# A change to a kernel

A Trainium2 kernel in raw Bass. Each change is traced through the code before it is run; then its result is given, and at the end why.

## The inputs

From the reference program:

~~~python
D_MODEL = 1024
BATCH = 1
SEQ = 512
DEPTH = 1
D_RNN = 1280
N_RNN_BLOCKS = 10
RNN_BLOCK = D_RNN // N_RNN_BLOCKS
RNN_CONV_WIDTH = 4
LRU_C = 8.0
N_HEADS = 8
HEAD_DIM = 128
D_ATTN = N_HEADS * HEAD_DIM
Q_BLOCK = 128
D_FF = 3 * D_MODEL
FFN_CONV_WIDTH = 3
RMS_EPS = 1e-6
SPLIT_SIZES = (D_RNN, D_RNN, D_ATTN, D_ATTN, D_ATTN, N_HEADS, 2 * D_MODEL)
D_IN = sum(SPLIT_SIZES)
N_MOD = 6
kernel_name = "hybrid_rglru_fox_convffn_adaln"
_drawn_inputs = setup_inputs
def setup_inputs(seed: int = 0) -> dict:
    key = jax.random.key(seed)
    ks = iter(jax.random.split(key, 40))
    nrm = lambda shape, s: jax.random.normal(next(ks), shape, jnp.float32) * s
    L = DEPTH
    a0 = jax.random.uniform(next(ks), (L, D_RNN), jnp.float32, 0.9, 0.999)
    return {
        "x": nrm((BATCH, SEQ, D_MODEL), 1.0),
        "c": nrm((BATCH, D_MODEL), 1.0),
        "w_ada": nrm((L, D_MODEL, N_MOD * D_MODEL), D_MODEL ** -0.5),
        "b_ada": nrm((L, N_MOD * D_MODEL), 0.01),
        "g_norm1": 1.0 + nrm((L, D_MODEL), 0.02),
        "w_in": nrm((L, D_MODEL, D_IN), D_MODEL ** -0.5),
        "w_rnn_conv": nrm((L, RNN_CONV_WIDTH, D_RNN), RNN_CONV_WIDTH ** -0.5),
        "b_rnn_conv": nrm((L, D_RNN), 0.01),
        "w_lru_a": nrm((L, N_RNN_BLOCKS, RNN_BLOCK, RNN_BLOCK), RNN_BLOCK ** -0.5),
        "b_lru_a": nrm((L, D_RNN), 0.01),
        "w_lru_i": nrm((L, N_RNN_BLOCKS, RNN_BLOCK, RNN_BLOCK), RNN_BLOCK ** -0.5),
        "b_lru_i": nrm((L, D_RNN), 0.01),
        "lru_lambda": jnp.log(a0) - jnp.log1p(-a0),
        "b_fgate": 3.0 + nrm((L, N_HEADS), 0.1),
        "w_proj_rnn": nrm((L, D_RNN, D_MODEL), D_RNN ** -0.5),
        "w_proj_attn": nrm((L, D_ATTN, D_MODEL), D_ATTN ** -0.5),
        "w_out": nrm((L, D_MODEL, D_MODEL), D_MODEL ** -0.5),
        "g_norm2": 1.0 + nrm((L, D_MODEL), 0.02),
        "w_ffn_up": nrm((L, D_MODEL, 2 * D_FF), D_MODEL ** -0.5),
        "w_ffn_conv": nrm((L, FFN_CONV_WIDTH, D_FF), FFN_CONV_WIDTH ** -0.5),
        "b_ffn_conv": nrm((L, D_FF), 0.01),
        "w_ffn_down": nrm((L, D_FF, D_MODEL), D_FF ** -0.5),
        "w_ada_final": nrm((D_MODEL, 2 * D_MODEL), D_MODEL ** -0.5),
        "b_ada_final": nrm((2 * D_MODEL,), 0.01),
        "g_final": 1.0 + nrm((D_MODEL,), 0.02),
    }
def setup_inputs(seed=0):
    import zlib
    import numpy as np
    out = dict(_drawn_inputs(seed))
    spreads = {}
    factors = {'b_ada': 3.691,
     'g_norm1': 5.088,
     'b_rnn_conv': 8.0,
     'b_lru_a': 35.389,
     'b_lru_i': 31.582,
     'b_fgate': 64.0,
     'g_norm2': 4.952,
     'b_ffn_conv': 37.322,
     'b_ada_final': 5.46,
     'g_final': 9.714}
    for name, (base, spread) in spreads.items():
        noise = np.random.default_rng([zlib.crc32(name.encode()), seed]).standard_normal(out[name].shape)
        drawn = base * np.exp(spread * noise) if base else spread * noise
        out[name] = __import__('jax').numpy.asarray(drawn.astype(out[name].dtype))
    for name, factor in factors.items():
        out[name] = (out[name] * factor).astype(out[name].dtype)
    return out
~~~

## The kernel

This version passes the check below. Parts that the changes do not touch are left out, as marked.

~~~python
import concourse.bass as bass
from concourse import mybir
from contextlib import ExitStack
FP32 = mybir.dt.float32
F32R = mybir.dt.float32r
BF16 = mybir.dt.bfloat16
ACT = mybir.ActivationFunctionType
ALU = mybir.AluOpType
AX_X = mybir.AxisListType.X
ds = bass.ds
P = 128
T = 512
NB = T // P
D = 1024
KD = D // P
DR = 1280
NR = DR // P
H = 8
DFF = 3 * D
NF = DFF // P
EPS = 1e-6
# ... lines 22 to 25 left out
COL_XR, COL_GR = 0, DR
# ... lines 27 to 31 left out
C_RNN = 0
C_MIX = C_RNN + NR
C_ATT = C_MIX + 2 * KD
C_PRA = C_ATT + 4 * H // 2
C_OUT = C_PRA + KD // 2
# ... lines 37 to 55 stand in the diff
                 out):
    ctx = ExitStack()
    with ctx:
        def sem(name):
            return ctx.enter_context(nc.semaphore(name))
# ... lines 61 to 63 left out
        def at(name, kb, shape, dtype=FP32):
            return nc.alloc_sbuf_tensor_at(name, shape, dtype, offset=base + int(kb * KB))
        HI, LO = 0, 1
# ... lines 67 to 69 left out
        yrnn = at("yrnn", 80, [P, 2, NR, T], F32R)
        qk = at("qk", 80, [P, 2, 2, 2, T], F32R)
        sig_a = at("sig_a", 96, [P, KD, T])
# ... lines 73 to 79 stand in the diff
        rg = at("rg", 120, [P, 2, T])
# ... lines 81 to 85 left out
        xc = at("xc", 144, [P, 2, T])
# ... lines 87 to 96 stand in the diff
        prob = at("prob", 178, [P, 2, 1280])
# ... lines 98 to 103 left out
        cv = at("cv", 144, [P, 2, T])
# ... lines 105 to 111 stand in the diff
        fl1 = at("fl1", 194, [H, T])
# ... lines 113 to 125 stand in the diff
        bfg = at("bfg", 204.125, [H, 1])
# ... lines 127 to 133 stand in the diff
        ss2, rs2 = cols(40, NB), cols(44, NB)
        ms3, rs3 = cols(48, NB), cols(52, NB)
# ... lines 136 to 149 stand in the diff
        w_pr_v = w_proj_rnn[0].rearrange("(k p) n -> p k n", p=P)
# ... lines 151 to 154 left out
        w_la_v = w_lru_a[0].rearrange("n c d -> c n d")
        w_li_v = w_lru_i[0].rearrange("n c d -> c n d")
        x_v = x[0].rearrange("(b p) d -> p b d", p=P)
        out_v = out[0].rearrange("(b p) d -> p b d", p=P)
        vec_loaded = sem("vec_loaded")
# ... lines 160 to 173 stand in the diff
        w_used = sem("w_used")
        tile0 = sem("tile0")
# ... lines 176 to 181 stand in the diff
        lam_exp = sem("lam_exp")
        ms1_sum = sem("ms1_sum")
# ... lines 184 to 199 stand in the diff
        fl_mm = sem("fl_mm")
# ... lines 201 to 236 left out
        mb_mul = sem("mb_mul")
# ... lines 238 to 246 stand in the diff
        x1n_mm = sem("x1n_mm")
# ... lines 248 to 256 left out
        h2_lo = sem("h2_lo")
# ... lines 258 to 271 left out
        o_add = sem("o_add")
# ... lines 273 to 279 left out
        def wait_from(eng, s, value):
            if not isinstance(value, int) or value > 0:
                eng.wait_ge(s, value)
# ... lines 283 to 291 left out
        def _(sp):
            def load(c0, i, src, k, n, stride=2):
                s = c0 % 2
                sp.wait_ge(w_lo, c0 + 1 + stride * i)
                sp.dma_start(wraw[:, s, 0:k * n].rearrange("p (k n) -> p k n", k=k), src)\
# ... lines 297 to 318 stand in the diff
                load(C_MIX + 2, j, cols_of(w_pr_v, P * j, P), NR, P)
                load(C_MIX + 3, j, cols_of(w_in_v, COL_MR + 2 * P + P * j, P), KD, P)
                load_ada(4 + j, cols_of(w_ada_v, 4 * T + T * j, T))
            load(C_MIX + 14, 0, cols_of(w_pr_v, 6 * P, P), NR, P)
            load(C_MIX + 15, 0, cols_of(w_pr_v, 7 * P, P), NR, P)
            def load_nF(i4):
                row = nF_dram.rearrange("(a h) t -> a (h t)", a=1)[:, ds(i4 * (T // 2), 2 * T)]
# ... lines 326 to 342 left out
            for cc in range(4):
                load(C_PRA + cc, 0, cols_of(w_pa_v, 256 * cc, 256), KD, 256)
                if cc == 1:
                    sp.wait_ge(pv_mm, H)
                    sp.wait_ge(xT_stored, 16)
                    sp.dma_start(x1T[:, :, :], xT_dram).then_inc(xT_loaded, 16)
# ... lines 349 to 354 left out
            for idx in range(10, 12):
                load_up(idx - 9)
                load_ada(idx, cols_of(w_ada_v, T * idx, T))
            with sp.Fori(3, 7) as i:
                load_up(i)
# ... lines 360 to 371 stand in the diff
                load(C_DOWN + 1, i, rows_of[:, 2:4], 2, D)
            for b in range(NB):
                for half in range(2):
                    if b == NB - 1 and half == 1:
                        sp.wait_ge(o_last, 1)
                    else:
                        sp.wait_ge(o_add, 2 * b + half + 1)
                    cs = slice(T * half, T * half + T)
                    sp.dma_start(out_v[:, b, cs], o_nat[:, b, cs]).then_inc(out_stored, 16)
            sp.wait_ge(out_stored, 16 * 2 * NB)
        @block.gpsimd
        def _(pool):
# ... lines 384 to 391 left out
            pool.tensor_copy(identb[:, :], ident[:, :]).then_inc(consts, 1)
            pool.memset(ones[:, :], 1.0).then_inc(consts, 1)
            pool.memset(onesrow[:, :], 1.0).then_inc(consts, 1)
            with pool.Fori(0, NR // 2) as i:
                for t in range(2):
                    pool.wait_ge(sig_done, 4 * i + t + 1)
                    pool.wait_ge(conv_tap, 6 * i + 3 * t + 3)
                    pool.tensor_tensor(ig[:, t], ig[:, t], xc[:, t], ALU.mult).then_inc(ix_done, 1)
                for t in range(2):
                    pool.wait_ge(gelu_done, 2 * i + t + 1)
                    pool.wait_ge(scan_done, 2 * i + t + 1)
                    pool.tensor_tensor(gl[:, t], gl[:, t], th[:, t], ALU.mult).then_inc(y_done, 1)
# ... lines 404 to 410 stand in the diff
                s = c0 % 2
                ae.wait_ge(w_loaded[s], landed(c0, i, stride))
                ae.wait_ge(w_used, c0 + 1 + stride * i)
                ae.activation(wsplit[:, s, HI, 0:n], wraw[:, s, 0:n], ACT.Copy).then_inc(w_hi, 1)
            def rows(a, r0, src, n):
# ... lines 416 to 424 stand in the diff
            rows(1, V_BA - V_ROWS_A, as_rows(b_lru_a[0]), NR)
# ... lines 426 to 459 stand in the diff
                if t == 0:
                    ae.wait_ge(tile0, first(C_RNN, i))
                else:
                    ae.wait_ge(w_used, whole(C_RNN, i))
                ae.activation(xc[:, t], ps[:, t, :], ACT.Identity,
                              scale=vec[:, ds(V_CW + 3 * NR + t + 2 * i, 1)],
                              bias=vec[:, ds(V_CB + t + 2 * i, 1)]).then_inc(conv0, 1)
            def lru_high(i):
                ae.wait_ge(lru_loaded, 32 + 32 * i)
# ... lines 469 to 472 left out
            def gates_first(i):
# ... lines 474 to 481 left out
                for t in range(2):
                    ae.activation(ig[:, t], ps[:, 6 + t, :], ACT.Sigmoid,
                                  bias=vec[:, ds(V_BI + t + 2 * i, 1)]).then_inc(sig_done, 1)
                for t in range(2):
                    ae.activation(rg[:, t], ps[:, 4 + t, :], ACT.Sigmoid,
                                  bias=vec[:, ds(V_BA + t + 2 * i, 1)]).then_inc(sig_done, 1)
            def gates_exp(i, pair=(0, 1)):
                for t in pair:
                    ae.wait_ge(sig_done, 4 * i + 3 + t)
                    for dst, col, fn in ((av, sp_m8, ACT.Exp), (ev, sp_m16, ACT.Exp), (th, sp_p8, ACT.Tanh)):
                        ae.activation(dst[:, t], rg[:, t], fn, scale=col[:, ds(2 * i + t, 1)])\
                          .then_inc(exp_done, 1)
            def gates_sqrt(i):
                for t in range(2):
# ... lines 496 to 503 stand in the diff
                    gates_exp(i - 1)
                conv_first(i, 1)
                hi(C_RNN + 2, i)
# ... lines 507 to 623 left out
            for cc in range(4):
                hi(C_OUT + 1 + cc)
                for t in range(2):
# ... lines 627 to 629 left out
                    ae.activation(sq2[:, t], x1T[:, jt], ACT.Square).then_inc(sq_done, 1)
# ... lines 631 to 633 left out
            ae.activation(rs2, ss2, ACT.Sqrt).then_inc(ms2_sqrt, 1)
            hi(C_UP + 1)
            for k in range(KD):
                ae.wait_ge(h2_tmp, k + 1)
# ... lines 638 to 643 stand in the diff
                    n = 2 * (c0 - C_DOWN) + u
                    ae.wait_ge(act_done, n + 1 + 4 * i)
                    ae.activation(act_s[:, 2 * (c0 % 2) + u, HI], act[:, n + 4 * i], ACT.Copy)\
                      .then_inc(act_hi, 1)
            def up_step(i, following, weights=True):
                if weights:
                    hi(C_UP + 1, i)
                for t in range(2):
# ... lines 652 to 656 left out
                    ae.activation(cv[:, t], ps[:, t, :], ACT.Identity,
                                  scale=vec[:, ds(V_FW + 2 * NF + t + 2 * i, 1)],
                                  bias=vec[:, ds(V_FB + t + 2 * i, 1)]).then_inc(fconv0, 1)
# ... lines 660 to 672 left out
            for b in range(NB):
                for half in range(2):
                    n = 2 * b + half
                    ae.wait_ge(x2_add, n + 1)
                    ae.activation(sqe[:, b, half], x2[:, b, T * half:T * half + T], ACT.Square,
                                  accum_out=ss3[:, n:n + 1]).then_inc(ms3_sum, 1)
                ae.wait_ge(ms3_mean, 2 * b + 2)
                ae.activation(rs3[:, b:b + 1], ms3[:, b:b + 1], ACT.Sqrt).then_inc(ms3_sqrt, 1)
        @block.vector
        def _(ve):
            F = FP32
            def lo(c0, i=0, n=2048, stride=2):
                s = c0 % 2
                ve.wait_ge(w_hi, c0 + 1 + stride * i)
# ... lines 687 to 719 stand in the diff
                ins.then_inc(lam_step, 1)
                n += 1
                ve.wait_ge(lam_step, n)
            ve.wait_ge(lam_exp, 1)
# ... lines 724 to 731 left out
            lam_do(ve.tensor_tensor(lam_p, lam_p, lam_t, ALU.mult))
            lam_do(ve.tensor_scalar(lam_u, lam, -1.0, 0.0, ALU.mult, ALU.max))
            lam_do(ve.tensor_tensor(lam_p, lam_p, lam_u, ALU.add))
# ... lines 735 to 772 stand in the diff
            def conv(i, t):
                ve.wait_ge(conv0, 2 * i + t + 1)
                for d in range(1, 4):
                    if d > 1:
                        ve.wait_ge(conv_tap, 6 * i + 3 * t + d - 1)
                    ve.scalar_tensor_tensor(xc[:, t, d:T], ps[:, t, 0:T - d],
                                            vec[:, ds(V_CW + (3 - d) * NR + t + 2 * i, 1)], xc[:, t, d:T],
                                            ALU.mult, ALU.add).then_inc(conv_tap, 1)
            def xr_split(i, t):
                wait_from(ve, gate_mm, 4 * i)
                ve.wait_ge(conv_tap, 6 * i + 3 * t + 3)
                ve.tensor_copy(xrs[:, t, HI], xc[:, t]).then_inc(xr_part, 1)
# ... lines 785 to 797 left out
            def recur(i, t):
                ve.wait_ge(sqrt_done, 2 * i + t + 1)
                ve.wait_ge(ix_done, 2 * i + t + 1)
                ve.tensor_tensor(ig[:, t], ev[:, t], ig[:, t], ALU.mult).then_inc(u_done, 1)
# ... lines 802 to 804 left out
            def y_split(i, t):
                ve.wait_ge(y_done, 2 * i + t + 1)
                ve.tensor_copy(yrnn[:, HI, 2 * i + t], gl[:, t]).then_inc(y_part, 1)
                ve.wait_ge(y_part, 4 * i + 2 * t + 1)
# ... lines 809 to 815 stand in the diff
                    decay(i - 1, 0)
# ... lines 817 to 821 left out
                if inner:
                    recur(i - 1, 0)
                    recur(i - 1, 1)
                    y_split(i - 1, 0)
# ... lines 826 to 831 stand in the diff
                ve.wait_ge(sigr_done, j + 1)
                ve.wait_ge(w_used, whole(c0, i))
                ve.tensor_tensor(merged_a[:, j], ps[:, 2 if c0 != C_MIX + 15 else 3, :], merged_a[:, j], ALU.mult)\
# ... lines 835 to 1026 left out
            def up_step(i, following, idx=None, weights=True):
                if weights:
                    lo(C_UP + 1, i)
                for t in range(2):
# ... lines 1031 to 1033 left out
                    for d in range(1, 3):
                        if d > 1:
                            ve.wait_ge(fconv_tap, 4 * i + 2 * t + d - 1)
                        ve.scalar_tensor_tensor(cv[:, t, d:T], ps[:, t, 0:T - d],
                                                vec[:, ds(V_FW + (2 - d) * NF + t + 2 * i, 1)],
                                                cv[:, t, d:T], ALU.mult, ALU.add).then_inc(fconv_tap, 1)
                following(i)
                for t in range(2):
# ... lines 1042 to 1045 left out
                        ve.wait_ge(w_used, whole(C_UP + 1, i))
# ... lines 1047 to 1065 stand in the diff
                down_lo(C_DOWN + 2, i)
            down_lo(C_END - 1)
            def gate_y(b):
                for half in range(2):
                    n, cs = 2 * b + half, slice(T * half, T * half + T)
                    ve.wait_ge(down_mm, n + 1)
                    ve.tensor_tensor(x2[:, b, cs], ps[:, n, :], bc[:, 0, cs], ALU.mult).then_inc(x2_mul, 1)
                for half in range(2):
# ... lines 1074 to 1080 stand in the diff
                    gate_y(b + 1)
                ve.wait_ge(ms3_sum, 2 * b + 2)
                ve.tensor_tensor(ms3[:, b:b + 1], ss3[:, 2 * b:2 * b + 1], ss3[:, 2 * b + 1:2 * b + 2], ALU.add)\
# ... lines 1084 to 1088 left out
                ve.reciprocal(rs3[:, b:b + 1], rs3[:, b:b + 1]).then_inc(rs3_done, 1)
# ... lines 1090 to 1099 stand in the diff
            def mm3(dst, lhs, rhs, start, stop):
                te.matmul(dst, lhs(LO), rhs(HI), start=start, stop=False)
                te.matmul(dst, lhs(HI), rhs(LO), start=False, stop=False)
# ... lines 1103 to 1107 left out
            def project(c0, x_, bank, t, n=256, kk=KD, ready=None):
                for k in range(kk):
                    if ready:
                        ready(k)
                    ins = mm3(ps[:, bank, :], w_tile(c0 % 2, k, t, n), features(x_, k), k == 0, k == kk - 1)
                return ins
            def project2(c0, x_, bank, ready):
                for k in range(KD):
                    ready(k)
                    for t in range(2):
                        ins = mm3(ps[:, bank + t, :], w_tile(c0 % 2, k, t, 256), features(x_, k),
# ... lines 1119 to 1140 stand in the diff
                if k >= 4:
                    te.wait_ge(xT_copied, k - 3)
                for b in range(NB):
# ... lines 1144 to 1165 stand in the diff
                for t in range(2):
# ... lines 1167 to 1170 left out
            def rnn_step(i, peeled=False):
                te.wait_ge(w_lo, whole(C_RNN, i))
                if peeled:
                    project2(C_RNN, h, 0, lambda k: te.wait_ge(h_lo, k + 1))
                else:
                    te.wait_ge(conv_tap, 6 * i)
                    project(C_RNN, h, 0, 0).then_inc(tile0, 1)
# ... lines 1178 to 1189 left out
            def proj_rnn(c0, bank, i=0, y_ready=None):
                te.wait_ge(w_lo, whole(c0, i))
                project(c0, yrnn, bank, 0, P, NR, y_ready).then_inc(w_used, 1)
            te.wait_ge(conv_tap, 3 * NR)
            gate_mr(C_MIX, 0)
            gate_mr(C_MIX + 1, 1)
            te.wait_ge(gelu_done, NR)
            te.wait_ge(fw_lo, 1)
            for k in range(KD):
                ins = mm3(ps[0:H, 3, :], lambda part: fws[:, part, k], features(h, k), k == 0, k == KD - 1)
            ins.then_inc(fl_mm, 1)
# ... lines 1201 to 1213 stand in the diff
            te.wait_ge(fl_step, 6)
            for b in range(NB):
                ins = te.transpose(ps[:, 1, H * b:H * b + H], nF[:, P * b:P * b + P], ident[0:H, 0:H])
            ins.then_inc(nFq_mm, 1)
# ... lines 1218 to 1222 left out
            def v_proj(i):
                te.wait_ge(w_lo, whole(C_ATT + 2, i, 4))
                s = C_ATT % 2
                for b in range(NB):
                    if b % 2 == 0:
                        te.wait_ge(att_lo, 3 + b // 2 + 6 * i)
                    for k in range(KD):
                        ins = mm3(ps[:, b // 2, 256 * (b % 2):256 * (b % 2) + 256],
# ... lines 1231 to 1334 left out
            def x1_transposes(half, blocks=range(NB)):
                for b in blocks:
                    for j in range(4):
                        ins = te.transpose(ps[:, 4 + b, P * j:P * j + P], x1T[:, 4 * half + j, P * b:P * b + P],
# ... lines 1339 to 1358 left out
            for b in range(NB):
                ins = te.matmul(ps[:, 2, b:b + 1], sqacc[:, P * b:P * b + P], ones[:, 0:1], start=True, stop=True)
# ... lines 1361 to 1365 left out
            def up_step(i, peeled=False):
                te.wait_ge(w_lo, whole(C_UP, i))
                if peeled:
                    project2(C_UP, h, 0, lambda k: te.wait_ge(h2_lo, k + 1))
# ... lines 1370 to 1377 left out
            up_step(0, peeled=True)
# ... lines 1379 to 1387 stand in the diff
                return mm3(ps[:, 2 * b + half, :], lambda part: act_s[:, 2 * s + u, part, P * b:P * b + P],
                           lambda part: wsplit[:, s, part, D * u + T * half:D * u + T * half + T], start, stop)
            def down_chunk(c0, i=0, start=False):
                te.wait_ge(w_lo, whole(c0, i))
                te.wait_ge(act_lo, 2 * (c0 - C_DOWN) + 2 + 4 * i)
# ... lines 1393 to 1399 stand in the diff
                            ins = down_half(c0 % 2, u, b, half, start and u == 0, False)
                ins.then_inc(w_used, 1)
# ... lines 1402 to 1435 left out
~~~

## The check

Each version is built for the chip and then run in the instruction-level simulator with its race detector on. The run must end, and the outputs must be finite and agree with the reference within bounds. A version can fail by a data race, a semaphore race, a deadlock, NaN or inf, wrong values, a read of memory that it has not written, or a refusal by the build. The simulator fills memory that was never written with NaN and refuses most reads of bytes that still belong to an earlier tile.

## Change 1, to the kernel above

~~~diff
--- before.py
+++ after.py
@@ -37,19 +37,19 @@
 C_UP = C_OUT + KD // 2
 C_DOWN = C_UP + NF
 C_END = C_DOWN + NF // 2
-V_C, V_BADA = 0, KD
-V_G1 = V_BADA + 8 * KD
+V_BADA = 0
+V_G1 = V_BADA + 5 * KD
 V_CW = V_G1 + KD
 V_ROWS_A = V_CW + 4 * NR
 V_CB = V_ROWS_A
 V_BA, V_BI, V_LAM = V_CB + NR, V_CB + 2 * NR, V_CB + 3 * NR
 V_G2 = V_LAM + NR
-V_GF = V_G2 + KD
-V_ROWS_B = V_GF + KD
+V_ROWS_B = V_G2 + KD
 V_FW = V_ROWS_B
 V_FB = V_FW + 3 * NF
 V_END = V_FB + NF
-M_SH1, M_SC1, M_GT1, M_SH2, M_SC2, M_GT2, M_SHF, M_SCF = (KD * v for v in range(8))
+M_SH1, M_SC1, M_GT1, M_SH2, M_SC2 = (KD * v for v in range(5))
+N_COLS, N_START = 10, 4
 def hybrid_block(nc, x, c, w_ada, b_ada, g_norm1, w_in, w_rnn_conv, b_rnn_conv, w_lru_a, b_lru_a,
                  w_lru_i, b_lru_i, lru_lambda, b_fgate, w_proj_rnn, w_proj_attn, w_out, g_norm2,
                  w_ffn_up, w_ffn_conv, b_ffn_conv, w_ffn_down, w_ada_final, b_ada_final, g_final,
@@ -73,7 +73,6 @@
         x1T = at("x1T", 80, [P, KD, T])
         act = at("act", 80, [P, NF, T])
         x_nat = at("x_nat", 112, [P, NB, D])
-        xs_nat = at("xs_nat", 128, [P, NB, D])
         xT_out = at("xT_out", 80, [P, KD, T])
         yatt = at("yatt", 112, [P, 2, H, T], F32R)
         x1_nat = at("x1_nat", 128, [P, NB, D])
@@ -87,10 +86,14 @@
         xrs = at("xrs", 148, [P, 2, 2, T], F32R)
         lru_raw = at("lru_raw", 156, [P, 2, 2, P])
         lru_w = at("lru_w", 180, [P, 2, 2, 2, P], F32R)
-        sq1 = at("sq1", 144, [P, D])
+        sq1 = at("sq1", 96, [P, NB, D])
+        ada_first = at("ada_first", 128, [P, 6, 4, T])
         ada_raw = at("ada_raw", 160, [P, 2, 4, T])
         ada_acc = at("ada_acc", 176, [P, T])
+        ada_diag = at("ada_diag", 178, [P, T])
         htmp = at("htmp", 180, [P, 2, T])
+        diag1 = at("diag1", 184, [P, T])
+        cact_rows = at("cact_rows", 188, [P, KD, P])
         merged_a = at("merged_a", 144, [P, KD, T])
         pt = at("pt", 160, [P, 2, 1280], F32R)
         vh = at("vh", 170, [P, 2, NB, 2 * P], F32R)
@@ -105,7 +108,8 @@
         gg = at("gg", 148, [P, 2, T])
         act_s = at("act_s", 160, [P, 4, 2, T], F32R)
         sqe = at("sqe", 144, [P, NB, 2, T])
-        bc = at("bc", 176, [P, 3, D])
+        bc = at("bc", 178, [P, 3, D])
+        g_rows = at("g_rows", 190, [P, D])
         o_nat = at("o_nat", 80, [P, NB, D])
         x2 = at("x2", 96, [P, NB, D])
         nF = at("nF", 192, [H, T])
@@ -113,13 +117,12 @@
         fl2 = at("fl2", 196, [H, T])
         onesrow = at("onesrow", 198, [H, T])
         vrows = at("vrows", 192, [P, 3, P])
-        fin_rows = at("fin_rows", 194, [3 * KD, P])
         ident = at("ident", 200, [P, P])
         ones = at("ones", 200.5, [P, P])
         identb = at("identb", 201, [P, P], BF16)
         maskb = at("maskb", 201.25, [P, P], BF16)
         vec = at("vec", 201.5, [P, V_END])
-        mod = at("mod", 203, [P, 8 * KD])
+        mod = at("mod", 203, [P, 5 * KD])
         fw = at("fw", 203.25, [P, KD, H])
         fws = at("fws", 203.5, [P, 2, KD, H], F32R)
         nFq = at("nFq", 204, [P, NB, H])
@@ -127,7 +130,7 @@
         small = at("small", 204.25, [P, 160])
         def cols(a, n):
             return small[:, a:a + n]
-        cact, csig = cols(0, KD), cols(8, KD)
+        cact, csig, ccol = cols(0, KD), cols(8, KD), cols(152, KD)
         gs1 = cols(16, KD)
         gs2 = cols(24, KD)
         ss1, rs1 = cols(32, NB), cols(36, NB)
@@ -136,14 +139,12 @@
         lam_a, lam_e, lam_t, lam_u, lam_p = (cols(56 + NR * j, NR) for j in range(5))
         sp_m8, sp_m16, sp_p8 = (cols(106 + NR * j, NR) for j in range(3))
         ss3 = cols(136, 2 * NB)
-        fin_cols = at("fin_cols", 205, [P, 3 * KD])
         nmx = at("nmx", 205.125, [P, 2, NB])
         psum_row = at("psum_row", 205.25, [P, 2, NB])
         rsum = at("rsum", 205.375, [P, 2, NB])
         ps = ctx.enter_context(nc.psum_tensor("ps", [P, 8, T], FP32))
         xT_dram = nc.dram_tensor("xT_dram", [P, KD, T], FP32).ap()
         nF_dram = nc.dram_tensor("nF_dram", [H, T], FP32).ap()
-        fin_dram = nc.dram_tensor("fin_dram", [3 * KD, P], FP32).ap()
         w_in_v = w_in[0].rearrange("(k p) n -> p k n", p=P)
         w_ada_v = w_ada[0].rearrange("(k p) n -> p k n", p=P)
         w_adf_v = w_ada_final.rearrange("(k p) n -> p k n", p=P)
@@ -160,14 +161,15 @@
         small_loaded = sem("small_loaded")
         x_loaded = [sem(f"x_loaded{b}") for b in range(NB)]
         w_loaded = [sem(f"w_loaded{s}") for s in range(RING)]
+        c_loaded = sem("c_loaded")
+        ada_first_loaded = [sem(f"ada_first_loaded{n}") for n in range(2 * N_START)]
         ada_loaded = [sem(f"ada_loaded{s}") for s in range(2)]
         lru_loaded = sem("lru_loaded")
         xT_stored = sem("xT_stored")
         xT_loaded = sem("xT_loaded")
         nF_stored = sem("nF_stored")
         nF_loaded = sem("nF_loaded")
-        fin_stored = sem("fin_stored")
-        fin_loaded = sem("fin_loaded")
+        bc_loaded = sem("bc_loaded")
         out_stored = sem("out_stored")
         w_hi = sem("w_hi")
         w_lo = sem("w_lo")
@@ -176,6 +178,7 @@
         consts = sem("consts")
         vec_mm = sem("vec_mm")
         vec_ok = sem("vec_ok")
+        cact_row = sem("cact_row")
         csig_done = sem("csig_done")
         cact_done = sem("cact_done")
         lam_step = sem("lam_step")
@@ -184,16 +187,18 @@
         ms1_mean = sem("ms1_mean")
         ms1_sqrt = sem("ms1_sqrt")
         rs1_done = sem("rs1_done")
-        xs_done = sem("xs_done")
+        diag1_done = sem("diag1_done")
+        rs1_mm = sem("rs1_mm")
         xT_mm = sem("xT_mm")
         xT_copied = sem("xT_copied")
-        xsT_mm = sem("xsT_mm")
         gs_done = sem("gs_done")
         h_tmp = sem("h_tmp")
         h_hi = sem("h_hi")
         h_lo = sem("h_lo")
         ada_part = sem("ada_part")
         ada_mm = sem("ada_mm")
+        ada_pick = sem("ada_pick")
+        ada_sum = sem("ada_sum")
         ada_out = sem("ada_out")
         fw_hi = sem("fw_hi")
         fw_lo = sem("fw_lo")
@@ -238,9 +243,7 @@
         mb_add = sem("mb_add")
         mb_hi = sem("mb_hi")
         mb_lo = sem("mb_lo")
-        fin_done = sem("fin_done")
-        fin_mm = sem("fin_mm")
-        fin_row = sem("fin_row")
+        bc_done = sem("bc_done")
         x1_done = sem("x1_done")
         sq_done = sem("sq_done")
         sq_added = sem("sq_added")
@@ -297,22 +300,38 @@
                   .then_inc(w_loaded[s], 16)
             def load_ada(idx, src):
                 for s in range(2):
-                    wait_from(sp, ada_part, 8 * idx + 4 * s - 4)
+                    sp.wait_ge(ada_part, 8 * idx + 4 * s - 20)
                     sp.dma_start(ada_raw[:, s], src[:, 4 * s:4 * s + 4, :]).then_inc(ada_loaded[s], 16)
             def cols_of(v, col, n):
                 return v[:, :, ds(col, n)]
-            for idx in range(2):
-                load_ada(idx, cols_of(w_ada_v, T * idx, T))
+            def load_first(n):
+                if n >= 6:
+                    sp.wait_ge(ada_mm, 1)
+                sp.dma_start(ada_first[:, n % 6],
+                             cols_of(w_ada_v, T * (n // 2), T)[:, 4 * (n % 2):4 * (n % 2) + 4, :])\
+                  .then_inc(ada_first_loaded[n], 16)
+            sp.dma_start(ccol, c[0].rearrange("(k p) -> p k", p=P), allow_slow_non_contiguous=True)\
+              .then_inc(c_loaded, 16)
+            load_first(0)
+            load_first(1)
             for b in range(NB):
                 sp.dma_start(x_nat[:, b], x_v[:, b]).then_inc(x_loaded[b], 16)
-            for idx in range(2, 4):
-                load_ada(idx, cols_of(w_ada_v, T * idx, T))
-            with sp.Fori(0, NR // 2) as i:
+            for n in range(2, 6):
+                load_first(n)
+            load(C_RNN, 0, cols_of(w_in_v, COL_XR, 256), KD, 256)
+            load_first(6)
+            load_first(7)
+            load(C_RNN + 1, 0, cols_of(w_in_v, COL_GR, 256), KD, 256)
+            def load_lru(blocks):
+                sp.dma_start(lru_raw[:, 0], w_la_v[:, blocks, :]).then_inc(lru_loaded, 16)
+                sp.dma_start(lru_raw[:, 1], w_li_v[:, blocks, :]).then_inc(lru_loaded, 16)
+            sp.wait_ge(ada_part, 8)
+            load_lru(ds(0, 2))
+            with sp.Fori(1, NR // 2) as i:
                 load(C_RNN, i, cols_of(w_in_v, COL_XR + 256 * i, 256), KD, 256)
                 load(C_RNN + 1, i, cols_of(w_in_v, COL_GR + 256 * i, 256), KD, 256)
                 sp.wait_ge(lru_lo, 1 + i)
-                sp.dma_start(lru_raw[:, 0], w_la_v[:, ds(2 * i, 2), :]).then_inc(lru_loaded, 16)
-                sp.dma_start(lru_raw[:, 1], w_li_v[:, ds(2 * i, 2), :]).then_inc(lru_loaded, 16)
+                load_lru(ds(2 * i, 2))
             load(C_MIX, 0, cols_of(w_in_v, COL_MR, P), KD, P)
             load(C_MIX + 1, 0, cols_of(w_in_v, COL_MR + P, P), KD, P)
             with sp.Fori(0, KD - 2) as j:
@@ -360,12 +379,6 @@
                 load_ada(9 + i, cols_of(w_adf_v, T * i - 3 * T, T))
             with sp.Fori(7, NF // 2) as i:
                 load_up(i)
-            sp.wait_ge(fin_row, 1)
-            sp.dma_start(fin_dram, fin_rows[:, :]).then_inc(fin_stored, 16)
-            sp.wait_ge(fin_stored, 16)
-            sp.dma_start(bc[:, :, :].rearrange("p v d -> p (v d)"),
-                         fin_dram.rearrange("(a r) n -> a (r n)", a=1).broadcast_to([P, 3 * D]))\
-              .then_inc(fin_loaded, 16)
             with sp.Fori(0, NF // 4) as i:
                 rows_of = w_dn_v[:, ds(4 * i, 4), :]
                 load(C_DOWN, i, rows_of[:, 0:2], 2, D)
@@ -404,7 +417,7 @@
             for n in range(2 * NB - 1):
                 b, cs = n // 2, slice(T * (n % 2), T * (n % 2) + T)
                 pool.wait_ge(o_mul, n + 1)
-                pool.tensor_tensor(o_nat[:, b, cs], o_nat[:, b, cs], bc[:, 2, cs], ALU.add).then_inc(o_add, 1)
+                pool.tensor_tensor(o_nat[:, b, cs], o_nat[:, b, cs], bc[:, 1, cs], ALU.add).then_inc(o_add, 1)
         @block.scalar
         def _(ae):
             def hi(c0, i=0, n=2048, stride=2):
@@ -416,9 +429,7 @@
                 ae.dma_start(vrows[r0:r0 + n, a], src).then_inc(vec_loaded, 16)
             def as_rows(v):
                 return v.rearrange("(r p) -> r p", p=P)
-            rows(0, V_C, as_rows(c[0]), KD)
-            rows(0, V_BADA, as_rows(b_ada[0]), 6 * KD)
-            rows(0, V_BADA + 6 * KD, as_rows(b_ada_final), 2 * KD)
+            rows(0, V_BADA, as_rows(b_ada[0])[0:5 * KD], 5 * KD)
             rows(0, V_G1, as_rows(g_norm1[0]), KD)
             rows(0, V_CW, w_rnn_conv[0].rearrange("t (r p) -> (t r) p", p=P), 4 * NR)
             rows(1, V_CB - V_ROWS_A, as_rows(b_rnn_conv[0]), NR)
@@ -426,34 +437,34 @@
             rows(1, V_BI - V_ROWS_A, as_rows(b_lru_i[0]), NR)
             rows(1, V_LAM - V_ROWS_A, as_rows(lru_lambda[0]), NR)
             rows(1, V_G2 - V_ROWS_A, as_rows(g_norm2[0]), KD)
-            rows(1, V_GF - V_ROWS_A, as_rows(g_final), KD)
             rows(2, V_FW - V_ROWS_B, w_ffn_conv[0].rearrange("t (r p) -> (t r) p", p=P), 3 * NF)
             rows(2, V_FB - V_ROWS_B, as_rows(b_ffn_conv[0]), NF)
             ae.dma_start(fw[:, :, :], w_in_v[:, :, COL_FL:COL_FL + H]).then_inc(small_loaded, 16)
             ae.dma_start(bfg[:, :], b_fgate[0].rearrange("(h a) -> h a", a=1)).then_inc(small_loaded, 16)
-            ae.wait_ge(vec_ok, 1)
-            ae.activation(csig, vec[:, V_C:V_C + KD], ACT.Sigmoid).then_inc(csig_done, 1)
-            ae.wait_ge(lam_step, 1)
-            ae.activation(lam_e, lam_a, ACT.Exp).then_inc(lam_exp, 1)
+            ae.wait_ge(c_loaded, 16)
+            ae.activation(csig, ccol, ACT.Sigmoid).then_inc(csig_done, 1)
             for b in range(NB):
                 ae.wait_ge(x_loaded[b], 16)
-                wait_from(ae, ms1_sum, b)
-                ae.activation(sq1[:, :], x_nat[:, b], ACT.Square, accum_out=ss1[:, b:b + 1])\
+                ae.activation(sq1[:, b], x_nat[:, b], ACT.Square, accum_out=ss1[:, b:b + 1])\
                   .then_inc(ms1_sum, 1)
-            ae.wait_ge(ms1_mean, 1)
-            ae.activation(rs1, ss1, ACT.Sqrt).then_inc(ms1_sqrt, 1)
             for k in range(KD):
                 ae.wait_ge(xT_mm, k + 1)
                 ae.activation(xT_out[:, k], ps[:, 2 + k % 4, :], ACT.Copy).then_inc(xT_copied, 1)
             ae.wait_ge(xT_copied, KD)
             ae.dma_start(xT_dram, xT_out[:, :, :]).then_inc(xT_stored, 16)
+            ae.wait_ge(ms1_mean, 1)
+            ae.activation(rs1, ss1, ACT.Sqrt).then_inc(ms1_sqrt, 1)
+            ae.wait_ge(lam_step, 1)
+            ae.activation(lam_e, lam_a, ACT.Exp).then_inc(lam_exp, 1)
             ae.wait_ge(small_loaded, 32)
             ae.activation(fws[:, HI].rearrange("p k h -> p (k h)"),
                           fw[:, :, :].rearrange("p k h -> p (k h)"), ACT.Copy).then_inc(fw_hi, 1)
             hi(C_RNN)
+            hi(C_RNN + 1)
             for k in range(KD):
                 ae.wait_ge(h_tmp, k + 1)
-                ae.activation(h[:, HI, k], htmp[:, k % 2], ACT.Copy).then_inc(h_hi, 1)
+                ae.activation(h[:, HI, k], htmp[:, k % 2], ACT.Identity,
+                              bias=mod[:, M_SH1 + k:M_SH1 + k + 1]).then_inc(h_hi, 1)
             def conv_first(i, t):
                 wait_from(ae, xr_part, 4 * i + 2 * t - 2)
                 wait_from(ae, ix_done, 2 * i + t - 1)
@@ -496,8 +507,8 @@
                     ae.wait_ge(q_done, 2 * i + t + 1)
                     ae.activation(ev[:, t], ev[:, t], ACT.Sqrt).then_inc(sqrt_done, 1)
             def rnn_step(i, inner=True):
-                hi(C_RNN + 1, i)
                 if inner:
+                    hi(C_RNN + 1, i)
                     gates_first(i - 1)
                 conv_first(i, 0)
                 if inner:
@@ -638,6 +649,12 @@
                 ae.activation(h[:, HI, k], htmp2[:, k % 2], ACT.Identity,
                               bias=mod[:, M_SH2 + k:M_SH2 + k + 1]).then_inc(h2_hi, 1)
             x1_rows(1)
+            ae.wait_ge(h2_lo, KD)
+            for dst, src in ((bc[:, 0], b_ada[:, 5 * D:6 * D]),
+                             (bc[:, 1:3].rearrange("p v d -> p (v d)"),
+                              b_ada_final.rearrange("(a n) -> a n", a=1)),
+                             (g_rows[:, :], g_final.rearrange("(a n) -> a n", a=1))):
+                ae.dma_start(dst, src.broadcast_to([P, src.shape[1]])).then_inc(bc_loaded, 16)
             def down_hi(c0, i=0):
                 hi(c0, i)
                 for u in range(2):
@@ -687,33 +704,65 @@
                 ve.tensor_tensor(wsplit[:, s, LO, 0:n], wraw[:, s, 0:n],
                                  wsplit[:, s, HI, 0:n].bitcast(F), ALU.subtract).then_inc(w_lo, 1)
             def ada(idx):
-                wait_from(ve, ada_mm, idx)
+                first_ones = isinstance(idx, int) and idx < N_START
+                if not (first_ones and idx == 2):
+                    ve.wait_ge(ada_mm, idx)
                 for k in range(KD):
-                    if k % 4 == 0:
-                        ve.wait_ge(ada_loaded[k // 4], 16 + 16 * idx)
-                    w = ada_raw[:, k // 4, k % 4]
+                    if first_ones:
+                        if k % 4 == 0:
+                            ve.wait_ge(ada_first_loaded[2 * idx + k // 4], 16)
+                        w = ada_first[:, (2 * idx + k // 4) % 6, k % 4]
+                    else:
+                        if k % 4 == 0:
+                            ve.wait_ge(ada_loaded[k // 4], 16 * (idx - N_START) + 16)
+                        w = ada_raw[:, k // 4, k % 4]
                     if k == 0:
                         ve.tensor_scalar(ada_acc[:, :], w, cact[:, 0:1], None, ALU.mult)\
                           .then_inc(ada_part, 1)
                     else:
-                        ve.wait_ge(ada_part, 8 * idx + k)
+                        ve.wait_ge(ada_part, 8 * (idx - 2) + k)
                         ve.scalar_tensor_tensor(ada_acc[:, :], w, cact[:, k:k + 1], ada_acc[:, :],
                                                 ALU.mult, ALU.add).then_inc(ada_part, 1)
             def ada_store(idx):
                 ve.wait_ge(ada_mm, idx + 1)
-                ve.tensor_tensor(mod[:, ds(4 * idx, 4)], ps[:, 6, 0:4], vec[:, ds(V_BADA + 4 * idx, 4)],
-                                 ALU.add).then_inc(ada_out, 1)
+                ve.tensor_tensor(ada_diag[:, :].rearrange("p (j n) -> p j n", j=4),
+                                 ps[:, 6, :].rearrange("p (j n) -> p j n", j=4),
+                                 ident[:, :].rearrange("p (a n) -> p a n", a=1).broadcast_to([P, 4, P]),
+                                 ALU.mult).then_inc(ada_pick, 1)
+                ve.wait_ge(ada_pick, idx + 1)
+                m = mod[:, ds(4 * idx, 4)]
+                ve.tensor_reduce(m, ada_diag[:, :].rearrange("p (j n) -> p j n", j=4), AX_X, ALU.add)\
+                  .then_inc(ada_sum, 1)
+                ve.wait_ge(ada_sum, idx + 1)
+                ve.tensor_tensor(m, m, vec[:, ds(V_BADA + 4 * idx, 4)], ALU.add).then_inc(ada_out, 1)
+            def ada_store_row(idx):
+                ve.wait_ge(ada_mm, idx + 1)
+                row = bc[:, :, :].rearrange("p v d -> p (v d)")[:, ds(T * idx - T * N_COLS, T)]
+                ve.tensor_tensor(row, ps[:, 6, :], row, ALU.add).then_inc(ada_out, 1)
             ve.sem_inc(w_lo, RING)
             ve.sem_inc(lru_lo, 1)
+            ve.wait_ge(csig_done, 1)
+            ve.tensor_tensor(cact, ccol, csig, ALU.mult).then_inc(cact_done, 1)
+            ve.wait_ge(cact_done, 1)
+            ve.wait_ge(consts, 6)
+            for k in range(KD):
+                ve.tensor_scalar(cact_rows[:, k], ones[:, :], cact[:, k:k + 1], None, ALU.mult)\
+                  .then_inc(cact_row, 1)
             ve.wait_ge(vec_mm, 1)
             ve.tensor_copy(vec[:, :], ps[:, 0, 0:V_END]).then_inc(vec_ok, 1)
             ve.wait_ge(vec_ok, 1)
             lam = vec[:, V_LAM:V_LAM + NR]
             ve.scalar_tensor_tensor(lam_a, lam, -1.0, lam, ALU.mult, ALU.min).then_inc(lam_step, 1)
-            ve.wait_ge(csig_done, 1)
-            ve.tensor_tensor(cact, vec[:, V_C:V_C + KD], csig, ALU.mult).then_inc(cact_done, 1)
-            ve.wait_ge(cact_done, 1)
-            ada(0)
+            ada_store(0)
+            ve.wait_ge(ms1_sum, NB)
+            ve.tensor_scalar(ss1, ss1, 1.0 / D, EPS, ALU.mult, ALU.add).then_inc(ms1_mean, 1)
+            ve.wait_ge(ms1_sqrt, 1)
+            ve.reciprocal(rs1, rs1).then_inc(rs1_done, 1)
+            ve.wait_ge(rs1_done, 1)
+            for b in range(NB):
+                ve.tensor_scalar(diag1[:, P * b:P * b + P], ident[:, :], rs1[:, b:b + 1], None, ALU.mult)\
+                  .then_inc(diag1_done, 1)
+            ada(2)
             n = 1
             def lam_do(ins):
                 nonlocal n
@@ -735,38 +784,29 @@
             lam_do(ve.tensor_scalar(sp_m8, lam_p, -LRU_C, None, ALU.mult))
             lam_do(ve.tensor_scalar(sp_m16, lam_p, -2 * LRU_C, None, ALU.mult))
             lam_do(ve.tensor_scalar(sp_p8, lam_p, LRU_C, None, ALU.mult))
-            ada(1)
-            ada_store(0)
-            ve.wait_ge(ms1_sum, NB)
-            ve.tensor_scalar(ss1, ss1, 1.0 / D, EPS, ALU.mult, ALU.add).then_inc(ms1_mean, 1)
-            ve.wait_ge(ms1_sqrt, 1)
-            ve.reciprocal(rs1, rs1).then_inc(rs1_done, 1)
-            ve.wait_ge(rs1_done, 1)
-            for b in range(NB):
-                ve.tensor_scalar(xs_nat[:, b], x_nat[:, b], rs1[:, b:b + 1], None, ALU.mult)\
-                  .then_inc(xs_done, 1)
             ada_store(1)
-            ada(2)
+            ada_store(2)
             ve.wait_ge(fw_hi, 1)
             ve.tensor_tensor(fws[:, LO].rearrange("p k h -> p (k h)"), fw[:, :, :].rearrange("p k h -> p (k h)"),
                              fws[:, HI].rearrange("p k h -> p (k h)").bitcast(F), ALU.subtract).then_inc(fw_lo, 1)
             lo(C_RNN)
             ada(3)
-            ada_store(2)
+            lo(C_RNN + 1)
             ada_store(3)
             ve.wait_ge(ada_out, 4)
             ve.scalar_tensor_tensor(gs1, mod[:, M_SC1:M_SC1 + KD], 1.0, vec[:, V_G1:V_G1 + KD],
                                     ALU.add, ALU.mult).then_inc(gs_done, 1)
             ve.wait_ge(gs_done, 1)
+            ve.wait_ge(rs1_mm, 1)
+            ve.wait_ge(xT_copied, KD)
             def h_low(k):
                 ve.wait_ge(h_hi, k + 1)
-                ve.tensor_tensor(h[:, LO, k], htmp[:, k % 2], h[:, HI, k].bitcast(F), ALU.subtract)\
-                  .then_inc(h_lo, 1)
+                ve.scalar_tensor_tensor(h[:, LO, k], htmp[:, k % 2], mod[:, M_SH1 + k:M_SH1 + k + 1],
+                                        h[:, HI, k].bitcast(F), ALU.add, ALU.subtract).then_inc(h_lo, 1)
             for k in range(KD):
-                ve.wait_ge(xsT_mm, k + 1)
                 wait_from(ve, h_lo, k - 1)
-                ve.tensor_scalar(htmp[:, k % 2], ps[:, 2 + k % 4, :], gs1[:, k:k + 1],
-                                 mod[:, M_SH1 + k:M_SH1 + k + 1], ALU.mult, ALU.add).then_inc(h_tmp, 1)
+                ve.scalar_tensor_tensor(htmp[:, k % 2], xT_out[:, k], gs1[:, k:k + 1], ps[:, 7, :],
+                                        ALU.mult, ALU.mult).then_inc(h_tmp, 1)
                 if k:
                     h_low(k - 1)
             h_low(KD - 1)
@@ -809,7 +849,8 @@
                 ve.tensor_tensor(yrnn[:, LO, 2 * i + t], gl[:, t], yrnn[:, HI, 2 * i + t].bitcast(F),
                                  ALU.subtract).then_inc(y_part, 1)
             def rnn_step(i, inner=True):
-                lo(C_RNN + 1, i)
+                if inner:
+                    lo(C_RNN + 1, i)
                 conv(i, 0)
                 xr_split(i, 0)
                 if inner:
@@ -826,6 +867,7 @@
                     y_split(i - 1, 1)
             rnn_step(0, inner=False)
             ve.wait_ge(xT_stored, 16)
+            ve.wait_ge(h_tmp, KD)
             with ve.Fori(1, NR // 2) as i:
                 rnn_step(i)
             def gate_product(j, c0, i=0):
@@ -1047,19 +1089,15 @@
                     ve.tensor_tensor(act[:, 2 * i + t], gg[:, t], ps[:, 2 + t, :], ALU.mult)\
                       .then_inc(act_done, 1)
                 if idx is not None:
-                    ada_store(idx)
+                    ada_store_row(idx)
             up_step(0, lambda i: lo(C_UP + 2, i), weights=False)
+            ve.wait_ge(bc_loaded, 48)
             with ve.Fori(1, 7) as i:
                 up_step(i, lambda i: lo(C_UP + 2, i), 9 + i)
             ve.wait_ge(ada_out, 16)
-            ve.tensor_copy(fin_cols[:, 0:KD], mod[:, M_GT2:M_GT2 + KD]).then_inc(fin_done, 1)
-            ve.scalar_tensor_tensor(fin_cols[:, KD:2 * KD], mod[:, M_SCF:M_SCF + KD], 1.0,
-                                    vec[:, V_GF:V_GF + KD], ALU.add, ALU.mult).then_inc(fin_done, 1)
-            ve.tensor_copy(fin_cols[:, 2 * KD:3 * KD], mod[:, M_SHF:M_SHF + KD]).then_inc(fin_done, 1)
+            ve.scalar_tensor_tensor(bc[:, 2], bc[:, 2], 1.0, g_rows[:, :], ALU.add, ALU.mult).then_inc(bc_done, 1)
             with ve.Fori(7, NF // 2 - 1) as i:
                 up_step(i, lambda i: lo(C_UP + 2, i))
-            ve.wait_ge(fin_mm, 1)
-            ve.tensor_copy(fin_rows[:, :], ps[0:3 * KD, 7, 0:P]).then_inc(fin_row, 1)
             up_step(NF // 2 - 1, lambda i: down_lo(C_DOWN))
             with ve.Fori(0, NF // 4 - 1) as i:
                 down_lo(C_DOWN + 1, i)
@@ -1074,7 +1112,7 @@
                     n, cs = 2 * b + half, slice(T * half, T * half + T)
                     ve.wait_ge(x2_mul, n + 1)
                     ve.tensor_tensor(x2[:, b, cs], x2[:, b, cs], x1_nat[:, b, cs], ALU.add).then_inc(x2_add, 1)
-            ve.wait_ge(fin_loaded, 16)
+            ve.wait_ge(bc_done, 1)
             gate_y(0)
             for b in range(NB):
                 if b + 1 < NB:
@@ -1090,10 +1128,10 @@
                 ve.wait_ge(rs3_done, b + 1)
                 for half in range(2):
                     cs = slice(T * half, T * half + T)
-                    ve.scalar_tensor_tensor(o_nat[:, b, cs], x2[:, b, cs], rs3[:, b:b + 1], bc[:, 1, cs],
+                    ve.scalar_tensor_tensor(o_nat[:, b, cs], x2[:, b, cs], rs3[:, b:b + 1], bc[:, 2, cs],
                                             ALU.mult, ALU.mult).then_inc(o_mul, 1)
             ve.wait_ge(o_mul, 2 * NB)
-            ve.tensor_tensor(o_nat[:, NB - 1, T:D], o_nat[:, NB - 1, T:D], bc[:, 2, T:D], ALU.add)\
+            ve.tensor_tensor(o_nat[:, NB - 1, T:D], o_nat[:, NB - 1, T:D], bc[:, 1, T:D], ALU.add)\
               .then_inc(o_last, 1)
         @block.tensor
         def _(te):
@@ -1119,22 +1157,26 @@
                                   k == 0, k == KD - 1)
                         if k == KD - 1:
                             ins.then_inc(tile0 if t == 0 else w_used, 1)
-            def ada_columns(idx):
-                te.wait_ge(ada_part, 8 * idx + 8)
+            def ada_total(idx):
+                te.wait_ge(ada_part, 8 * (idx - 2) + 8)
+                te.wait_ge(ada_out, idx)
+                te.matmul(ps[:, 6, :], ones[:, :], ada_acc[:, :], start=True, stop=True).then_inc(ada_mm, 1)
+            def ada_whole(idx):
                 wait_from(te, ada_out, idx)
-                for j in range(4):
-                    ins = te.matmul(ps[:, 6, j:j + 1], ada_acc[:, P * j:P * j + P], ones[:, 0:1],
-                                    start=True, stop=True)
+                for k in range(KD):
+                    if k % 4 == 0:
+                        te.wait_ge(ada_first_loaded[2 * idx + k // 4], 16)
+                    ins = te.matmul(ps[:, 6, :], cact_rows[:, k], ada_first[:, 2 * idx + k // 4, k % 4],
+                                    start=k == 0, stop=k == KD - 1)
                 ins.then_inc(ada_mm, 1)
             te.sem_inc(w_used, RING)
-            te.wait_ge(consts, 6)
-            te.wait_ge(vec_loaded, 16 * 13)
+            te.wait_ge(cact_row, KD)
+            ada_whole(0)
+            te.wait_ge(vec_loaded, 16 * 10)
             te.transpose(ps[:, 0, 0:V_ROWS_A], vrows[0:V_ROWS_A, 0], ident[0:V_ROWS_A, 0:V_ROWS_A])
             nb_, nc_ = V_ROWS_B - V_ROWS_A, V_END - V_ROWS_B
             te.transpose(ps[:, 0, V_ROWS_A:V_ROWS_B], vrows[0:nb_, 1], ident[0:nb_, 0:nb_])
             te.transpose(ps[:, 0, V_ROWS_B:V_END], vrows[0:nc_, 2], ident[0:nc_, 0:nc_]).then_inc(vec_mm, 1)
-            ada_columns(0)
-            ada_columns(1)
             for b in range(NB):
                 te.wait_ge(x_loaded[b], 16)
             for k in range(KD):
@@ -1144,22 +1186,11 @@
                     ins = te.transpose(ps[:, 2 + k % 4, P * b:P * b + P], x_nat[:, b, P * k:P * k + P],
                                        ident[:, :])
                 ins.then_inc(xT_mm, 1)
-            def xs_transposes(k):
-                if k < 4:
-                    te.wait_ge(xT_copied, k + 5)
-                else:
-                    te.wait_ge(h_tmp, k - 3)
-                for b in range(NB):
-                    ins = te.transpose(ps[:, 2 + k % 4, P * b:P * b + P], xs_nat[:, b, P * k:P * k + P],
-                                       ident[:, :])
-                ins.then_inc(xsT_mm, 1)
-            te.wait_ge(xs_done, NB)
-            for k in range(4):
-                xs_transposes(k)
-            ada_columns(2)
-            ada_columns(3)
-            for k in range(4, KD):
-                xs_transposes(k)
+            te.wait_ge(diag1_done, NB)
+            te.matmul(ps[:, 7, :], ones[:, :], diag1[:, :], start=True, stop=True).then_inc(rs1_mm, 1)
+            ada_whole(1)
+            ada_total(2)
+            ada_total(3)
             def rnn_gates(i):
                 te.wait_ge(lru_lo, 2 + i)
                 wait_from(te, sig_done, 4 * i)
@@ -1201,13 +1232,13 @@
             proj_rnn(C_MIX + 2, 2, 0, lambda k: te.wait_ge(y_part, 2 * k + 2))
             te.wait_ge(sigr_done, 2)
             gate_mr(C_MIX + 3, 0)
-            ada_columns(4)
+            ada_total(4)
             with te.Fori(1, KD - 2) as j:
                 te.wait_ge(mixa_done, j)
                 proj_rnn(C_MIX + 2, 2, j)
                 te.wait_ge(sigr_done, j + 2)
                 gate_mr(C_MIX + 3, 0, j)
-                ada_columns(4 + j)
+                ada_total(4 + j)
             te.wait_ge(mixa_done, KD - 2)
             proj_rnn(C_MIX + 14, 2)
             proj_rnn(C_MIX + 15, 3)
@@ -1379,9 +1410,7 @@
             te.wait_ge(x1n_done, 2 * NB)
             with te.Fori(1, 7) as i:
                 up_step(i)
-                ada_columns(9 + i)
-            te.wait_ge(fin_done, 3)
-            te.transpose(ps[0:3 * KD, 7, 0:P], fin_cols[:, :], ident[:, :]).then_inc(fin_mm, 1)
+                ada_total(9 + i)
             with te.Fori(7, NF // 2) as i:
                 up_step(i)
             def down_half(s, u, b, half, start, stop):
@@ -1393,7 +1422,7 @@
                 for u in range(2):
                     for b in (2, 3, 0, 1):
                         if start and u == 0 and b == 2:
-                            te.wait_ge(fin_row, 1)
+                            te.wait_ge(ada_out, 16)
                         if start and u == 0 and b == 0:
                             te.wait_ge(act_done, NF)
                         for half in range(2):
~~~

### Trace

1. The diff in order.
   - Offsets: V_* shrink, M_* drops to five names, and N_COLS=10, N_START=4 are added.
   - SBUF: `xs_nat`, `fin_rows` and `fin_cols` go. `sq1` moves to 96; `ada_first` (128), `ada_diag` (178), `diag1` (184), `cact_rows` (188) and `g_rows` (190) are new; `bc` moves to 178.
   - Semaphores: `c_loaded`, `ada_first_loaded[8]`, `cact_row`, `diag1_done`, `rs1_mm`, `ada_pick`, `ada_sum`, `bc_loaded`, `bc_done` come; `fin_*`, `xs_done`, `xsT_mm` go.
   - SP: `load_ada` threshold, `load_first`, weight loads 0 and 1 hoisted, `load_lru` behind `ada_part`.
   - ACT: `c` as columns, fewer vector rows, sqrt later, shift added in the `h` activation, `bc` loads.
   - VE: `ada`, `ada_store`, `ada_store_row`, `cact_rows`, `diag1`, new `h` formula, tail with `bc`.
   - PE: `ada_total`, `ada_whole`, a broadcast matmul into bank 7; xs transposes and the fin transpose go.

2. Offsets. V_G1=40, V_CW=48, V_ROWS_A=88, V_G2=128, V_ROWS_B=136, V_FB=208, V_END=232. `vec` takes 928 B from 201.5 KiB and ends at 202.41, below 203. `mod` has 40 columns and `ada_store` 9 ends at column 40. Vector loads are 3+5+2=10, which matches `16 * 10`.

3. Addresses in KiB: `xT_out` 80–96, `sq1` 96–112, `x_nat` 112–128, `ada_first` 128–176 in six slots of 8. Slot 0 is 128–136, slot 2 144–152, slot 3 152–160, slots 4 and 5 160–176. `ada_raw` is 160–176, `ada_acc` 176–178, `ada_diag` 178–180, `htmp` 180–184, `diag1` 184–186, `cact_rows` 188–192. `xc` is 144–148, `xrs` 148–156, `lru_raw` 156–158. So slots 2 and 3 share bytes with `xc`, `xrs` and `lru_raw`, and slots 4 and 5 with `ada_raw`.

4. Who reads each slot? n=0,1 (slots 0,1) go to `ada_whole(0)`; n=2,3 (slots 2,3) to `ada_whole(1)` on PE; n=4,5 (slots 4,5) to `ada(2)` on VE; n=6,7 return to slots 0,1 for `ada(3)`. The reload of slots 0,1 stands behind `sp.wait_ge(ada_mm, 1)`, which `ada_whole(0)` gives. That reuse is ordered.

5. Is `ada_raw` loaded too early over slots 4,5? `load_ada(4)` waits `ada_part` 12 for s=0 and 16 for s=1. `ada(2)` brings it to 8 and `ada(3)` to 16, so both slots have been read. At idx 9, s=0 the wait is 52; `ada(8)` runs from 48 and its fourth step makes 52. Closed.

6. Is `xc` written over slot 2 before PE has read it? ACT's `conv_first(0, 0)` waits on `tile0`, incremented by a `project2` matmul queued after `ada_whole(1)`. The Trainium skill's TensorE page states that MATMULs start and complete in program order. `xrs` follows through `conv_tap`. Closed.

7. Is `lru_raw` written over slot 3 before PE has read it? `ada_whole(1)` reads `ada_first[:, 2 * idx + k // 4, k % 4]`; for k=6 that is slot 3, element 2, bytes 152+4=156 to 158, exactly `lru_raw`. The writers are the two DMAs of `load_lru(ds(0, 2))`, issued after `sp.wait_ge(ada_part, 8)`.
   - `ada_part` reaches 8 when `ada(2)` ends on VE. For idx 2, `if not (first_ones and idx == 2)` skips its `ada_mm` wait.
   - Before it, VE has waited on `csig_done`, `cact_done`, `consts`, `vec_mm`, `vec_ok`, `ada_mm` 1 (in `ada_store(0)`), `ada_pick`, `ada_sum`, `ms1_sum`, `ms1_sqrt`, `rs1_done`; inside it, on `ada_first_loaded[4]` and `[5]` and on its own `ada_part`.
   - `ada_whole(1)` ends with `ada_mm` 2. VE first waits for 2 in `ada_store(1)`, after `ada(2)` and the whole `lam` chain.

8. Does another SP wait cover it? Before `load_lru` SP has `load_first(6)` and `(7)` with `ada_mm` 1, and the loads of C_RNN and C_RNN + 1 with `w_lo` 1 and 2. `ve.sem_inc(w_lo, RING)` opens the start of that ring (slots are `c0 % 2`). Even if those waits needed more, `lo(C_RNN)` comes after `ada_store(2)`, and the ring is used as two slots free at start, so they add no order here. Nothing in SP's past shows `ada_mm` 2.

9. Is it late in practice? PE waits `diag1_done` NB, runs one 512-column matmul, then begins `ada_whole(1)`. VE begins `ada(2)` directly after issuing the same `diag1` writes. Both run side by side, and PE also waits on `ada_first_loaded[2]` and `[3]`. No semaphore joins them, so the DMA write and the PE read of 156–158 are unordered.

10. Is the write of n=3 into slot 3 also at issue? VE does not wait on `ada_first_loaded[3]` before `ada_part` 8, and SP never does.

11. Deadlock? PE: `ada_whole(0)`, transposes, `diag1_done`, `ada_whole(1)` after `ada_out` 1, `ada_total(2)` after `ada_out` 2. VE: `ada_store(0)`, `diag1`, `ada(2)`, `lam`, stores 1 and 2, `ada(3)`, store 3. ACT's sqrt waits `ms1_mean`, given before VE waits `ms1_sqrt`. The order meets.

12. Values. `h` is x·rs·gs1 plus shift, high part with bias, low part by `(htmp + shift) - hi`. `ada_total` sums over partitions into every row, and the diagonal mask picks the column. Row idx 10–15 maps to bc[0] gate, bc[1] shift, bc[2] scale; the tail uses each so. Banks 6 and 7 are read by VE before `rnn_gates` writes them. `yrnn` at 80–120 is written after `xT_stored`, `h_tmp` KD and `ms1_sum`. No fault there.

13. `bc` 178–190 and `g_rows` 190–194 are loaded after `h2_lo` KD. `ada_diag` is last used at idx 9, since rows 10–15 do not use it, and `act_s` ends at 176. The users of that range in the hidden lines do not decide anything here.

14. The forecast rests on steps 7–9: the first `lru_raw` load shares bytes 156–158 with the weights that `ada_whole(1)` still reads, and the wait on `ada_part` 8 does not prove that read. A race detector should report a data race at that place.

Verdict before the run: it fails with a data race (chance of passing: 6 in 100).

### Result

The version failed with a data race.

~~~text
RaceCondition: Single-core race (core 0)
WRITE(lru_raw_69) without proper synchronization with prior op READ(ada_first_72) which is PE instruction #51, but this WRITE is only synchronized with PE instructions through #43. The current op is SDMA packets on HWDGE queue of SP (qSPDynamicHW) engines 0,1,2,3,4,5,6,7,8,9,10,11,12,13,14,15 (#15 on engine 0).
Prior Instruction I-2805 :  PE Matmult out=[dt.float32@ps_set+3072:[[4096, 128], [1, 512]]] in=[dt.float32@ada_first_72_set+7168:[[12288, 128], [1, 512]], dt.float32@cact_rows_78_set+768:[[1024, 128], [1, 128]]] start_tensor_calc=False stop_tensor_calc=False tile_size=(128, 128) tile_position=(0, 0) 
Current Instruction I-139 :  SP DMACopy wait:S[ada_part]>=8 out=[dt.float32@lru_raw_69_set:[[512, 128], [128, 2], [1, 128]]] in=[dt.float32@in_w_lru_a_set:[[128, 128], [16384, 2], [1, 128]]] queue=qSPDynamicHW mode=Copy oob_is_err=True cce_op=AluOpType.bypass single_packet=False ant_dge_precooked=True  update:S[lru_loaded]+=16
~~~

## Trying a fix

Step 7 found it. The READ at `ada_first_72_set+7168` is 3·2048 + 2·512, slot 3 element 2; `cact_rows_78_set+768` gives k=6 of `ada_whole(1)`. I-139, behind `S[ada_part]>=8`, writes `lru_raw` there. The repair needs `ada_mm` 2, which follows that read.

~~~diff
--- before.py
+++ after.py
@@ -326,5 +326,5 @@
                 sp.dma_start(lru_raw[:, 0], w_la_v[:, blocks, :]).then_inc(lru_loaded, 16)
                 sp.dma_start(lru_raw[:, 1], w_li_v[:, blocks, :]).then_inc(lru_loaded, 16)
-            sp.wait_ge(ada_part, 8)
+            sp.wait_ge(ada_mm, 2)
             load_lru(ds(0, 2))
             with sp.Fori(1, NR // 2) as i:
~~~

`ada_mm` 2 comes from the last matmul of `ada_whole(1)`, after all its reads and after its wait for `ada_first_loaded[3]`, so both the read and the earlier write of slot 3 are ordered. `lru_raw` touches no slot of `ada(2)`. No cycle arises, because everything PE needs there from SP is issued earlier. The remaining risk is an overlap in left-out lines, such as users of 184 to 194 KiB, that this race hid. Chance of passing: 85 in 100.

The patched version passed the check.

The pass confirms that `sp.wait_ge(ada_mm, 2)` orders the load and that the new wait closes no deadlock; it does not isolate the pair of step 10, and the patched version was not run on a chip. It cures the fault. The wait asks for a little more than the reported read: the `lru_raw` load now also waits for the k = 7 matmul, which reads 158 to 160 KiB. No second place to mend shows in the printed lines.

## Why change 1 failed

The deciding rule is in the Trainium skill's architecture page: engines run in parallel, and unsynchronised access to the same memory is a real hazard. Progress of VE proves of PE only what VE has waited for; at `ada_part` 8 that reaches PE instruction #43, the last `x_nat` transpose, and not `ada_whole(1)`. Before the change `ada_first` did not exist, and `ada_raw` began at 160 KiB, beyond `lru_raw`. On a chip PE could read gate weights in place of `w_ada`; not run.

The trace in hindsight. Step 7 decided it, and holds. One reason in step 8 is false. It leans on `RING`, whose value is left out, and its "Even if those waits needed more" runs backwards: a wait that needed `lo(C_RNN)` would have come after the `ada_mm` 3 of `ada_store(2)` and would have ordered the load. The message's bound of 43 settles that no such order existed. Step 13 leaves hidden users of the `bc` range unchecked; the pass shows no fault there. Step 10's pair, the load of n=3 against the `lru_raw` load, is no fault and is not in the message; the patched version orders it too, since PE waits on `ada_first_loaded[3]` before it raises `ada_mm` to 2.

To carry over. When a change lays a staging buffer over bytes that a later DMA fills, list the engine that reads each slot, and check that the DMA's wait proves that engine's last read.
